# A change to a kernel

A Trainium2 kernel in Tile. Each change is traced through the code before it is run; then its result is given, and at the end why.

## The inputs

From the reference program:

~~~python
D_MODEL = 2048
BATCH = 1
SEQ = 512
DEPTH = 2
N_META = 16
CHUNK = 128
NORM_EPS = 1e-6
HEAD_NORM_EPS = 1e-5
S5_WIDTH = D_MODEL // 2
S5_GROUP_SIZE = 16
S5_GROUPS = S5_WIDTH // S5_GROUP_SIZE
S5_STATE = 64
MLSTM_WIDTH = 3 * D_MODEL // 2
MLSTM_HEADS = 8
MLSTM_HEAD_DIM = MLSTM_WIDTH // MLSTM_HEADS
MLSTM_CONV = 4
QKV_BLOCK = 4
AB_INNER = S5_WIDTH + MLSTM_WIDTH
AB_IN = 2 * AB_INNER
SSD_INNER = 2 * D_MODEL
SSD_HEAD_DIM = 64
SSD_HEADS = SSD_INNER // SSD_HEAD_DIM
SSD_STATE = 128
SSD_GROUPS = 8
SSD_HPG = SSD_HEADS // SSD_GROUPS
SSD_CONV = 4
SSD_CONV_DIM = SSD_INNER + 2 * SSD_GROUPS * SSD_STATE
SSD_IN = SSD_INNER + SSD_CONV_DIM + SSD_HEADS
N_EVEN = (DEPTH + 1) // 2
N_ODD = DEPTH // 2
kernel_name = 'hybrid_s5_mlstm_ssd_meta'
F32 = jnp.float32
_first_inputs = setup_inputs
_narrow_inputs = setup_inputs
~~~

The reference program's inputs, by name, type and shape:

~~~text
x: float32 [1, 512, 2048]
meta_tokens: float32 [16, 2048]
ab_norm: float32 [1, 2048]
ab_w_in: float32 [1, 2048, 8192]
s5_lambda_re: float32 [1, 64, 64]
s5_lambda_im: float32 [1, 64, 64]
s5_log_dt: float32 [1, 64]
s5_b_re: float32 [1, 64, 64, 16]
s5_b_im: float32 [1, 64, 64, 16]
s5_c_re: float32 [1, 64, 16, 64]
s5_c_im: float32 [1, 64, 16, 64]
s5_d: float32 [1, 1024]
s5_glu_w: float32 [1, 1024, 1024]
s5_glu_b: float32 [1, 1024]
ml_conv_w: float32 [1, 4, 3072]
ml_conv_b: float32 [1, 3072]
ml_wq: float32 [1, 768, 4, 4]
ml_wk: float32 [1, 768, 4, 4]
ml_wv: float32 [1, 768, 4, 4]
ml_w_gate: float32 [1, 9216, 16]
ml_b_gate: float32 [1, 16]
ml_norm: float32 [1, 3072]
ml_skip: float32 [1, 3072]
ab_w_out: float32 [1, 4096, 2048]
ssd_norm: float32 [1, 2048]
ssd_w_in: float32 [1, 2048, 10304]
ssd_conv_w: float32 [1, 4, 6144]
ssd_conv_b: float32 [1, 6144]
ssd_dt_bias: float32 [1, 64]
ssd_a_log: float32 [1, 64]
ssd_d: float32 [1, 64]
ssd_gnorm: float32 [1, 4096]
ssd_w_out: float32 [1, 4096, 2048]
final_norm: float32 [2048]
~~~

## The kernel

This version passes the check below. Parts that the changes do not touch are left out, as marked.

~~~python
import math
from contextlib import ExitStack
import numpy as np
import concourse.bass as bass
import concourse.tile as tile
from concourse import mybir
from concourse._compat import with_exitstack
from concourse.masks import make_identity
F32 = mybir.dt.float32
F32R = mybir.dt.float32r
AF = mybir.ActivationFunctionType
ALU = mybir.AluOpType
AX = mybir.AxisListType
PSUM = bass.MemoryType.PSUM
DRAM = bass.MemoryType.DRAM
D_MODEL, SEQ, N_META = 2048, 512, 16
T = SEQ + N_META
KD = D_MODEL // 128
HALF = T // 2
FULL = ((0, HALF), (HALF, HALF))
REAL = ((N_META, SEQ),)
RMS_EPS, HEAD_EPS = 1e-6, 1e-5
S5_W, S5_TILES = 1024, 8
ML_W, ML_HEADS, ML_HD, ML_TILES = 3072, 8, 384, 24
PARTS = ((0, 256), (256, 272))
ML_TB = ((0, 128), (128, 128), (256, 128), (384, 128), (512, 16))
SSD_IN, SSD_H, SSD_G = 4096, 64, 8
CHUNKS = ((0, 16), (16, 128), (144, 128), (272, 128), (400, 128))
# ... lines 29 to 31 left out
PI_IN = float(np.nextafter(np.float32(math.pi), np.float32(0)))
ROUND = 12582912.0
GELU_C = math.sqrt(2.0 / math.pi)
@with_exitstack
def hybrid_trunk(ctx: ExitStack, tc: tile.TileContext, io, out):
    nc = tc.nc
    V, S, G, PE = nc.vector, nc.scalar, nc.gpsimd, nc.tensor
    def tt(out, a, b, op, eng=None):
        (eng or V).tensor_tensor(out=out, in0=a, in1=b, op=op)
    def mul(out, a, b):
        tt(out, a, b, ALU.mult)
    def add(out, a, b):
        tt(out, a, b, ALU.add)
    def sub(out, a, b):
        tt(out, a, b, ALU.subtract)
    def ts(out, a, s1, op0, s2=None, op1=None):
        if op1 is None:
            V.tensor_scalar(out=out, in0=a, scalar1=s1, scalar2=None, op0=op0)
        else:
            V.tensor_scalar(out=out, in0=a, scalar1=s1, scalar2=s2, op0=op0, op1=op1)
    def stt(out, a, s, b, op0, op1):
        V.scalar_tensor_tensor(out=out, in0=a, scalar=s, in1=b, op0=op0, op1=op1)
    def act(out, a, func, **kw):
        S.activation(out=out, in_=a, func=func, **kw)
    def move(out, a):
        nc.sync.dma_start(out=out, in_=a)
    def mm(o, w, x, start, stop):
        PE.matmul(o, lhsT=w, rhs=x, start=start, stop=stop)
    cp = ctx.enter_context(tc.tile_pool(name="consts", bufs=1))
    wp = ctx.enter_context(tc.tile_pool(name="weights", bufs=1))
    xp = ctx.enter_context(tc.tile_pool(name="xhl", bufs=KD))
    zp = ctx.enter_context(tc.tile_pool(name="conv", bufs=1))
    dp = ctx.enter_context(tc.tile_pool(name="spill", bufs=1, space=DRAM))
    psg = ctx.enter_context(tc.tile_pool(name="psg", bufs=3, space=PSUM))
    psp = ctx.enter_context(tc.tile_pool(name="psp", bufs=2, space=PSUM))
    pss = ctx.enter_context(tc.tile_pool(name="pss", bufs=1, space=PSUM))
    def pair():
        return psp.tile([128, 2, 512], F32, tag="p", name="p")
    def single():
        return pss.tile([128, 512], F32, tag="s", name="s")
    ident = cp.tile([128, 128], F32, name="ident")
    make_identity(nc, ident)
    mask = cp.tile([128, 128], F32, name="mask")
    G.memset(mask, 1.0)
    ones_r = cp.tile([128, 128], F32R, name="ones_r")
# ... lines 77 to 80 left out
    eps = cp.tile([128, 1], F32, name="eps")
    G.memset(eps, RMS_EPS)
    def param(name, shape):
        t = cp.tile(shape, F32, name=name)
        move(t, io[name])
        return t
    g0 = param("g0", [128, KD])
    def wload(src, n=1024, pool=None, ahead=True, bufs=3):
        raw = wp.tile([128, 1024], F32, tag="wraw", bufs=3, name="wraw")
        h, l = ((pool or wp).tile([128, 1024], F32R, tag=t, bufs=bufs, name=t) for t in ("wh", "wl"))
        with tc.high_priority(offset=1000 if ahead else 0):
            nc.sync.dma_start(out=raw[:, :n], in_=src)
            S.copy(h[:, :n], raw[:, :n])
            sub(l[:, :n], raw[:, :n], h[:, :n].bitcast(F32))
        return h, l
    def split(dst, src, scale=None):
        h, l = dst[:, 0], dst[:, 1]
        if scale is None:
            S.copy(h, src)
            sub(l, src, h.bitcast(F32))
        else:
            act(h, src, AF.Identity, scale=scale)
            stt(l, src, scale, h.bitcast(F32), ALU.mult, ALU.subtract)
    def banks(cols):
        return [psg.tile([128, 512], F32, tag="g", name="g") for _ in cols]
    def gemm(srcs, xs, evac, cols=FULL, m=128, nk=8, ws={}):
        ps = banks(cols)
        total = len(srcs) * nk * 3
        cnt = [0] * len(cols)
        for ci, src in enumerate(srcs):
            h, l = ws[0, ci] if (0, ci) in ws else wload(src, nk * m)
            for hf in range(len(cols)) if ci % 2 == 0 else reversed(range(len(cols))):
                c0, cn = cols[hf]
                for k in range(nk):
# ... lines 115 to 118 left out
        with tc.high_priority(offset=1500):
            for hf, (c0, cn) in enumerate(cols):
                evac(hf, c0, cn, ps[hf][:m, :cn])
    def gemms(srcs, xs, evacs, pss, cols=FULL, nk=8, ws={}):
        last = len(srcs[0]) * nk - 1
        for ci in range(len(srcs[0])):
            hl = [ws[j, ci] if (j, ci) in ws else wload(s[ci], nk * 128) for j, s in enumerate(srcs)]
            for k in range(nk):
# ... lines 127 to 135 left out
    def rstd_of(dst, ps, scale, tmp):
        act(tmp, ps, AF.Sqrt, scale=scale, bias=eps[:dst.shape[0]])
        V.reciprocal(out=dst, in_=tmp)
    def silu2(dst, a, th):
        act(th, a, AF.Tanh, scale=0.5)
        stt(dst, th, 1.0, a, ALU.add, ALU.mult)
    def col_sums(parts, a, h, l):
        S.copy(h, a)
        tt(l, a, h.bitcast(F32), ALU.subtract, G)
        for ps, c0, cn in parts:
            for n, x in enumerate((h, l)):
                mm(ps, ones_r, x[:, c0:c0 + cn], n == 0, n == 1)
    def halves(ap):
        return ap.rearrange("p (a b) -> p a b", a=2)
    rstd = cp.tile([128, T], F32, name="rstd")
    xs = []
    def sum_sq(acc, sq, first):
        if first:
            V.tensor_copy(out=acc, in_=sq)
        else:
            add(acc, acc, sq)
    def w0(m):
        return [io["w0"][m, :, c * 1024:(c + 1) * 1024] for c in range(2)]
    dcol = cp.tile([128, 15, 8], F32, name="dcol")
    p1 = ExitStack()
    cs5 = p1.enter_context(tc.tile_pool(name="s5c", bufs=1, reuse_waits="tile"))
    NT = 32
    lr = cs5.tile([128, NT], F32, name="lr")
    li = cs5.tile([128, NT], F32, name="li")
    dt = cs5.tile([128, NT], F32, name="dt")
    s5_d = cs5.tile([128, S5_TILES], F32, name="s5_d")
    def st(nm):
        return cs5.tile([128, NT], F32, name=nm)
    r, th, k_, sn, cs, t0, t1 = (st(x) for x in ("r", "th", "k_", "sn", "cs", "t0", "t1"))
    ar, ai, den, qr, qi = (st(x) for x in ("ar", "ai", "den", "qr", "qi"))
    ec = cs5.tile([128, 10, NT], F32, name="ec")
    es = cs5.tile([128, 10, NT], F32, name="es")
    nes = cs5.tile([128, 10, NT], F32, name="nes")
    def cmul(orr, oi, a, b, c, d, u, v):
        mul(u, a, c)
        mul(v, b, d)
        sub(orr, u, v)
        mul(u, a, d)
        mul(v, b, c)
        add(oi, u, v)
# ... lines 181 to 220 left out
    with tc.tile_pool(name="xin", bufs=KD) as ip:
        ws = {}
        def first_weights(j, ci, parts):
            pool = ip if ci else wp
            raw = wp.tile([128, 1024], F32, tag="wraw", bufs=3, name="wraw")
            h, l = (pool.tile([128, 1024], F32R, tag=t, bufs=3, name=t) for t in ("wh", "wl"))
            ws[j, ci] = h, l
            for a, b in parts:
                move(raw[:, a:b], first[j][ci][:, a:b])
                yield
                S.copy(h[:, a:b], raw[:, a:b])
                sub(l[:, a:b], raw[:, a:b], h[:, a:b].bitcast(F32))
                yield
        def early(k):
            xr = ip.tile([128, T], F32, tag="xr", name="xr")
            move(xr, io["hT"][:, k, :])
            yield
            x = xp.tile([128, 2, T], F32R, tag="x", name="x")
            split(x, xr, g0[:, k:k + 1])
            xs.append(x)
            xrs.append(xr)
            yield
        xrs = []
        pieces = ((0, 256), (256, 1024))
# ... lines 245 to 254 left out
        for xr in xrs:
            sqs.append(ip.tile([128, T], F32, tag="sq", bufs=KD, name="sq"))
# ... lines 257 to 260 left out
        s5_params()
        first_ps = [banks(FULL)] + [[p[:, 0], p[:, 1]] for p in (pair(), pair())]
        gemms(first, xs, (), first_ps, ws=ws)
        ss = [psg.tile([128, 512], F32, tag="g", name="g"), single()]
        tmp = ip.tile([128, T], F32, tag="sq", bufs=KD, name="sq")
        for hf, (c0, cn) in enumerate(FULL):
            mm(ss[hf][:, :cn], ones, acc[:, c0:c0 + cn], True, True)
            with tc.high_priority(offset=1500):
                rstd_of(rstd[:, c0:c0 + cn], ss[hf][:, :cn], 1.0 / D_MODEL, tmp[:, c0:c0 + cn])
    def scaled(dst, off=0):
        return lambda hf, c0, cn, p: mul(dst[:, off + c0:off + c0 + cn], p, rstd[:dst.shape[0], c0:c0 + cn])
    def scale_first(n, evac):
        for hf, (c0, cn) in enumerate(FULL):
            evac(hf, c0, cn, first_ps[n][hf][:, :cn])
    xcD = dp.tile([128, ML_TILES, T], F32, name="xcD")
    vD = dp.tile([128, ML_HEADS, 5, ML_HD], F32, name="vD")
    gD = dp.tile([128, S5_TILES, T], F32, name="gD")
    yD = dp.tile([128, 32, T], F32, name="yD")
    zD = dp.tile([128, 32, T], F32, name="zD")
    rowD = dp.tile([ML_HEADS, 2, T], F32, name="rowD")
    o1D = dp.tile([128, KD, T], F32, name="o1D")
    o2D = dp.tile([128, KD, T], F32, name="o2D")
    hD = dp.tile([128, KD, T], F32, name="hD")
    sp = p1.enter_context(tc.tile_pool(name="s5", bufs=1, reuse_waits="tile"))
    mp = p1.enter_context(tc.tile_pool(name="ml1", bufs=1, reuse_waits="tile"))
    def bc(col, n):
        return col.to_broadcast([128, n])
    def s5_tables(i):
        tab = sp.tile([128, 4, 2, HALF], F32, tag="tab", bufs=2, name="tab")
        tmp = sp.tile([128, 4, 32], F32, tag="tmp", bufs=1, name="tmp")
# ... lines 291 to 293 left out
        for n in range(9):
            p = 1 << n
            w = min(p, HALF - p)
            c, s = tab[:, :, 0, 0:w], tab[:, :, 1, 0:w]
            c2, s2 = tab[:, :, 0, p:p + w], tab[:, :, 1, p:p + w]
# ... lines 299 to 305 left out
            else:
                e = ec[:, n, q].unsqueeze(2).to_broadcast([128, 4, w])
                f = es[:, n, q].unsqueeze(2).to_broadcast([128, 4, w])
                for o, x, y, op in ((c2, s, f, ALU.subtract), (s2, s, e, ALU.add)):
                    tt(o, c, e if o is c2 else f, ALU.mult, G)
                    tt(tmp[:, :, :w], x, y, ALU.mult, G)
                    tt(o, o, tmp[:, :, :w], op, G)
        return tab
    def s5_maps(i):
        b = sp.tile([128, 2, 128], F32, tag="braw", bufs=1, name="braw")
        move(b, io["s5_b"][:, i])
        c = sp.tile([128, 2, 128], F32, tag="craw", bufs=2, name="craw")
        move(c, io["s5_c"][:, i])
        q = slice(4 * i, 4 * i + 4)
        bb = sp.tile([128, 2, 4, 3, 32], F32, tag="bbar", bufs=1, name="bbar")
        u = sp.tile([128, 2, 128], F32, tag="btmp", bufs=1, name="btmp")
        r4 = lambda a: a.rearrange("p (a b) -> p a b", a=4)
        e = qr[:, q].unsqueeze(2).to_broadcast([128, 4, 32])
        f = qi[:, q].unsqueeze(2).to_broadcast([128, 4, 32])
        cmul(bb[:, 0, :, 0], bb[:, 1, :, 0], r4(b[:, 0]), r4(b[:, 1]), e, f, r4(u[:, 0]), r4(u[:, 1]))
        for a in range(2):
            S.copy(bb[:, a, :, 1:3], bb[:, a, :, 0:1].to_broadcast([128, 4, 2, 32]))
        G.tensor_scalar(out=c[:, 1], in0=c[:, 1], scalar1=-1.0, scalar2=None, op0=ALU.mult)
        return bb, c
    def s5_rows(bb):
        ps = pair()
        for a in range(2):
            for k in range(4):
                PE.transpose(out=ps[:96, a, 128 * k:128 * k + 128], in_=bb[:, a, k].rearrange("p r c -> p (r c)"), identity=ident)
        bt = sp.tile([96, 2, 512], F32R, tag="bt", bufs=2, name="bt")
        S.copy(bt, ps[:96])
        sub(bt[64:96], ps[64:96], bt[64:96].bitcast(F32))
        return bt
    def s5_inputs(u, hf):
        c0, cn = FULL[hf]
        hl = sp.tile([128, 2, HALF], F32R, tag="hl", bufs=1, name="hl")
        split(hl, u[:, c0:c0 + cn])
        us = sp.tile([96, 4, HALF], F32R, tag="us", bufs=2, name="us")
        for q in range(4):
            rows = slice(32 * q, 32 * q + 32)
            for n, a in enumerate((0, 1, 0)):
                S.copy(us[32 * n:32 * n + 32, q], hl[rows, a].bitcast(F32))
        return us
    def s5_main(i, u, bt, c, tab, us):
        zl = sp.tile([128, 2, 4], F32, tag="zl", bufs=2, name="zl")
        carry = sp.tile([128, 2, 4], F32, tag="carry", bufs=2, name="carry")
        def out_map(yps, left):
            for n in range(2):
                for q, x in left:
                    PE.matmul(yps[32 * q:32 * q + 32, :HALF], lhsT=c[:, n, 32 * q:32 * q + 32], rhs=x[:, n], start=n == 0, stop=n == 1, tile_position=(0, 32 * q))
        def finish(yps, c0, cn):
            y = sp.tile([128, HALF], F32, tag="y", bufs=2, name="y")
            y2 = sp.tile([128, HALF], F32, tag="y2", bufs=1, name="y2")
            stt(y, u[:, c0:c0 + cn], s5_d[:, i:i + 1], yps[:, :cn], ALU.mult, ALU.add)
            act(y2, y, AF.Square, scale=math.sqrt(0.044715))
            stt(y2, y2, 1.0, y, ALU.add, ALU.mult)
            act(y2, y2, AF.Tanh, scale=GELU_C)
            stt(y, y2, 1.0, y, ALU.add, ALU.mult)
            move(gD[:, i, c0:c0 + cn], y)
        left, yps = [], None
        for hf, (c0, cn) in enumerate(FULL):
            for q in range(4):
                j = 4 * i + q
                if len(left) == 4:
                    out_map(yps, left)
                    left = []
                if q == 0:
                    if hf:
                        finish(yps, *FULL[0])
                    yps = single()
                bu = pair()
                for a in range(2):
                    mm(bu[:, a, :cn], bt[:, a, 128 * q:128 * q + 128], us[:, q], True, True)
                if hf == 0 and q == 2:
                    us_next = s5_inputs(u, 1)
                p1_ = sp.tile([128, 2, HALF], F32, tag="p1_", bufs=1, name="p1_")
                p2_ = sp.tile([128, 2, HALF], F32, tag="p2_", bufs=1, name="p2_")
                x = sp.tile([128, 2, HALF], F32, tag="x", bufs=4, name="x")
                z = sp.tile([128, 2, HALF], F32, tag="z", bufs=1, name="z")
                cc, sc = tab[:, q], tab[:, q, ::-1]
                mul(p1_, bu[:, :, :cn], cc)
                mul(p2_, bu[:, :, :cn], sc)
                add(p1_[:, 0], p1_[:, 0], p1_[:, 1])
                sub(p2_[:, 0], p2_[:, 1], p2_[:, 0])
                for a, src in ((0, p1_), (1, p2_)):
                    V.tensor_tensor_scan(out=z[:, a], data0=bc(r[:, j:j + 1], HALF), data1=src[:, 0],
                                         initial=0.0 if hf == 0 else carry[:, a, q:q + 1], op0=ALU.mult, op1=ALU.add)
                if hf == 0:
                    S.copy(zl[:, :, q], z[:, :, HALF - 1])
                mul(p1_, z, cc)
                mul(p2_, z, sc)
                sub(x[:, 0], p1_[:, 0], p1_[:, 1])
                add(x[:, 1], p2_[:, 0], p2_[:, 1])
                left.append((q, x))
                yield
            if hf == 0:
                us = us_next
                tq = sp.tile([128, 2, 4], F32, tag="tq", bufs=2, name="tq")
                j4 = slice(4 * i, 4 * i + 4)
                cmul(carry[:, 0], carry[:, 1], zl[:, 0], zl[:, 1], ec[:, 9, j4], es[:, 9, j4], tq[:, 0], tq[:, 1])
        out_map(yps, left)
        finish(yps, *FULL[1])
    cw = mp.tile([128, ML_TILES, 4], F32, name="cw")
    move(cw, io["ml_cw"])
    cb = mp.tile([128, ML_TILES], F32, name="cb")
    move(cb, io["ml_cb"])
    wqkv = mp.tile([128, 288], F32, name="wqkv")
    move(wqkv, io["ml_wc"])
    wvm = mp.tile([128, ML_TILES], F32, name="wvm")
    V.tensor_reduce(out=wvm, in_=wqkv.rearrange("p (k a j) -> p k a j", a=3, j=4)[:, :, 2], axis=AX.X, op=ALU.add)
    ts(wvm, wvm, 1.0 / ML_HD, ALU.mult)
    vgs = []
    def vg_():
        if not vgs:
            vgs.append(pair())
        return vgs[0]
    gacc = mp.tile([128, 5, 40], F32, name="gacc")
    G.memset(gacc, 0.0)
    def conv_silu(xf, w, b, dst, twice=False):
        acc = zp.tile([128, T], F32, tag="acc", bufs=2, name="acc")
        with tc.high_priority(offset=1000):
            act(acc, xf[:, 3:], AF.Identity, scale=w[:, 3:4], bias=b)
            for k in (2, 1, 0):
                stt(acc, xf[:, k:k + T], w[:, k:k + 1], acc, ALU.mult, ALU.add)
            if twice:
                silu2(dst, acc, dst)
            else:
                act(dst, acc, AF.Silu)
    def ml_in(h, kt):
        mt = 3 * h + kt
        xf = mp.tile([128, T + 3], F32, tag="xf", bufs=3, name="xf")
        G.memset(xf[:, 0:3], 0.0)
        if mt == 0:
            scale_first(1, scaled(xf, 3))
        else:
            gemm(w0(16 + mt), xs, scaled(xf, 3))
        xc = mp.tile([128, T], F32, tag="xc", bufs=3, name="xc")
        conv_silu(xf, cw[:, mt], cb[:, mt:mt + 1], xc)
        move(xcD[:, mt], xc)
        return xf, xc
    def ml_maps(h):
        wg = mp.tile([128, 36, 16], F32, tag="wg", bufs=1, name="wg")
        move(wg, io["ml_wg"][:, h])
        wv = mp.tile([128, 3, 145], F32, tag="wv", bufs=1, name="wv")
        move(wv[:, :, 0:128], io["ml_wv"][:, 3 * h:3 * h + 3])
        G.tensor_copy(out=wv[:, :, 128], in_=wvm[:, 3 * h:3 * h + 3])
        wc = wqkv[:, 36 * h:36 * h + 36].unsqueeze(2).to_broadcast([128, 36, 16])
        tt(wg, wg, wc, ALU.mult, G)
        w4 = wg.rearrange("p (a j) g -> p a j g", j=4)
        tt(w4[:, :, 0:2], w4[:, :, 0:2], w4[:, :, 2:4], ALU.add, G)
        gw = mp.tile([128, 3, 40], F32, tag="gw", bufs=1, name="gw")
        G.memset(gw, 0.0)
        w5 = wg.rearrange("p (k a j) g -> p k a j g", a=3, j=4)
        tt(wv[:, :, 129:145], w5[:, :, 2, 0], w5[:, :, 2, 1], ALU.add, G)
        tt(w5[:, :, 0, 0:2], w5[:, :, 0, 0:2], w5[:, :, 1, 0:2], ALU.add, G)
        tt(w5[:, :, 0, 0], w5[:, :, 0, 0], w5[:, :, 0, 1], ALU.add, G)
        for lo in (0, 8):
            G.tensor_copy(out=gw[:, :, 4 * lo:4 * lo + 8], in_=w5[:, :, 0, 0, lo:lo + 8])
        return wv, gw
    def ml_gates(h, xcs, gw):
        vg = vg_()
        for kt in range(3):
            for hf, (c0, cn) in enumerate(PARTS):
                PE.matmul(vg[64 * hf:64 * hf + 40, 1, :cn], lhsT=gw[:, kt], rhs=xcs[kt][:, c0:c0 + cn],
                          start=h == 0 and kt == 0, stop=False, tile_position=(0, 64 * hf))
    def ml_values(h, xfs, wv, js):
        vg = vg_()
        for j in js:
            s0, sn_ = ML_TB[j]
            for kt in range(3):
                mm(vg[:sn_, 0, 145 * kt:145 * kt + 145], xfs[kt][:, 3 + s0:3 + s0 + sn_], wv[:, kt], True, True)
            v3 = vg[:sn_, 0, 0:435].rearrange("p (k c) -> p k c", k=3)
            red = mp.tile([128, 17], F32, tag="red", bufs=2, name="red")
# ... lines 479 to 482 left out
            vc = mp.tile([128, 3, 128], F32, tag="vc", bufs=2, name="vc")
# ... lines 484 to 499 left out
    def gate2(n):
        z = zp.tile([128, T], F32, tag="acc", bufs=2, name="acc")
        s2 = zp.tile([128, T], F32, tag="s2", bufs=2, name="s2")
        if n == 0:
            scale_first(2, scaled(z))
        else:
            gemm(w0(8 + n if n < 8 else 32 + n), xs, scaled(z))
        with tc.high_priority(offset=1000):
            act(s2, z, AF.Silu)
            move(zD[:, n], s2)
    cols = {}
    def gate_rows():
        vg = vg_()
        for j, (s0, sn_) in enumerate(ML_TB):
            hf = j // 2 if j < 4 else 1
            c0 = PARTS[hf][0]
            PE.matmul(vg[64 * hf:64 * hf + 40, 1, s0 - c0:s0 - c0 + sn_], lhsT=gacc[:sn_, j], rhs=ident[:sn_, :sn_],
                      start=False, stop=j in (1, 4), tile_position=(0, 64 * hf))
        yield
        def rows(tag):
            return mp.tile([8, T], F32, tag=tag, bufs=3, name=tag)
        igrow = sp.tile([8, T], F32, tag="u", bufs=2, name="u")
        bg = mp.tile([128, 1], F32, name="bg")
# ... lines 523 to 525 left out
        for hf, (c0, cn) in enumerate(PARTS):
            b0 = 64 * hf
            act(igrow[:, c0:c0 + cn], vg[b0:b0 + 8, 1, :cn], AF.Identity, bias=bg[b0:b0 + 8])
            act(fg[:, c0:c0 + cn], vg[b0 + 32:b0 + 40, 1, :cn], AF.Identity, bias=bg[b0 + 32:b0 + 40])
        yield
        l1p = log1p_exp_neg_abs(lambda: rows("xc"), fg)
        yield
        lfrow = fg
        stt(lfrow, fg, 0.0, l1p, ALU.min, ALU.subtract)
        keep = rows("xf")
        G.memset(keep, 1.0)
        for s0, _ in ML_TB:
# ... lines 538 to 548 left out
        sub(ib, igrow, b)
        yield
        dl = mp.tile([8, 10], F32, name="dl")
        dps = psg.tile([128, 512], F32, tag="g", name="g")
        n = 0
        for j, (s0, sn_) in enumerate(ML_TB):
            for i in range(j, 5):
                seg = mp.tile([8, 128], F32, tag="seg", bufs=2, name="seg")
                if i == j:
                    V.tensor_copy(out=seg[:, :sn_], in_=ib[:, s0:s0 + sn_])
                else:
                    prev = ML_TB[i - 1]
                    tot = b[:, prev[0] + prev[1] - 1:prev[0] + prev[1]]
                    if i == j + 1:
                        V.tensor_copy(out=dl[:, j:j + 1], in_=tot)
                    else:
                        add(dl[:, j:j + 1], dl[:, j:j + 1], tot)
                    ts(seg[:, :sn_], ib[:, s0:s0 + sn_], dl[:, j:j + 1], ALU.add)
                PE.transpose(out=dps[:sn_, 8 * n:8 * n + 8], in_=seg[:, :sn_], identity=ident[:8, :8])
                cols[j, i] = n
                n += 1
        V.tensor_copy(out=dcol[:, 0:14].rearrange("p a b -> p (a b)"), in_=dps[:, 0:112])
        V.tensor_copy(out=dcol[:16, 14], in_=dps[:16, 112:120])
    def s5_in(i):
        u = sp.tile([128, T], F32, tag="u", bufs=2, name="u")
        if i == 0:
            scale_first(0, scaled(u))
        else:
            gemm(w0(i), xs, scaled(u))
        return u
    def s5_prepare(i):
        tab = s5_tables(i)
        yield
        bb, c = s5_maps(i)
        yield
        bt = s5_rows(bb)
        u = s5_u[i]
        us = s5_inputs(u, 0)
        yield s5_main(i, u, bt, c, tab, us)
    pre = s5_prepare(0)
    next(pre)
    s5_u = {0: s5_in(0)}
    head0 = ml_in(0, 0)
    gate2(0)
    next(pre)
    s5 = [next(pre)]
    def step():
        for g in s5:
            next(g, None)
    zs = list(range(1, 32))
    per = (4, 3, 3, 3, 3, 2, 2, 9)
    for i in range(8):
        mine = [zs.pop(0) for _ in range(per[i])]
        def more():
            if mine:
                gate2(mine.pop(0))
        xfs, xcs = [], []
        if i < 7:
            pre = s5_prepare(i + 1)
            next(pre)
        for kt in range(3):
            xf, xc = ml_in(i, kt) if i or kt else head0
            xfs.append(xf)
            xcs.append(xc)
            if kt == 0:
                wv, gw = ml_maps(i)
            step()
            s5 = s5[-1:]
        if i < 7:
            s5_u[i + 1] = s5_in(i + 1)
        else:
            more()
        step()
        ml_gates(i, xcs, gw)
        ml_values(i, xfs, wv, (0, 1))
        more()
        step()
        ml_values(i, xfs, wv, (2, 3, 4))
        if i < 7:
            next(pre)
        more()
        step()
        if i == 7:
            tail = gate_rows()
            next(tail)
        more()
        step()
        if i < 7:
            nxt = next(pre)
        else:
            next(tail)
        more()
        step()
        if i < 7:
            s5.append(nxt)
    for _ in tail:
        more()
        step()
    while mine:
        more()
        step()
    step()
    p1.close()
    op_ = ExitStack()
    op = op_.enter_context(tc.tile_pool(name="out0", bufs=1, reuse_waits="tile"))
    p2 = ExitStack()
    hp = p2.enter_context(tc.tile_pool(name="ml2", bufs=1, reuse_waits="tile"))
    gp1 = op.tile([128, KD], F32, name="gp1")
    move(gp1, io["g1"])
    nw = hp.tile([128, ML_TILES], F32, name="nw")
    move(nw, io["ml_nw"])
    sk = hp.tile([128, ML_TILES], F32, name="sk")
    move(sk, io["ml_sk"])
    W_AT = (0, 400, 800, 128, 0)
    v16 = hp.tile([128, ML_HD], F32, name="v16")
    w16 = [hp.tile([128, 16], F32, name=f"w16_{n}") for n in range(2)]
    for x in (v16, *w16):
        G.memset(x, 0.0)
    def ml_head2(h):
        xc = hp.tile([128, 3, T], F32, tag="xc3", bufs=2, name="xc3")
        move(xc, xcD[:, 3 * h:3 * h + 3])
        wt = hp.tile([128, 3, 2, 128], F32, tag="wt2", name="wt2")
        move(wt, io["ml_wt"][:, 3 * h:3 * h + 3])
        ae = hp.tile([128, 2, T], F32, tag="ae", bufs=1, name="ae")
        move(ae, rowD[h:h + 1].to_broadcast([128, 2, T]))
        def values():
            v = hp.tile([128, 2, ML_HD], F32, tag="v", name="v")
            move(v[:, 0], vD[:, h, 0])
            move(v[:, 1], vD[:, h, 3])
            move(v16[:16], vD[:16, h, 4])
            vhl = hp.tile([128, 2, 3, ML_HD], F32R, tag="vhl", name="vhl")
            raw = wp.tile([128, 1024], F32, tag="wraw", bufs=3, name="wraw")
            raw = raw[:, :2 * ML_HD].rearrange("p (a b) -> p a b", a=2)
            move(raw, vD[:, h, 1:3])
            for r_, x in ((v[:, 0:1], vhl[:, :, 0:1]), (raw, vhl[:, :, 1:3])):
                S.copy(x[:, 0], r_)
                sub(x[:, 1], r_, x[:, 0].bitcast(F32))
            return v, vhl
        mps = single()
        for kt in range(3):
            mm(mps[:, 128 * kt:128 * kt + 128], wt[:, kt, 1], wt[:, kt, 0], True, True)
        mw = hp.tile([128, 2, 384], F32R, tag="mw", name="mw")
        split(mw, mps[:, :384], ML_HD ** -0.5)
        xs_ = hp.tile([128, 2, 3 * T], F32R, tag="xs_", name="xs_")
        split(xs_, xc.rearrange("p a b -> p (a b)"))
        xs_ = xs_.rearrange("p a (k t) -> p a k t", k=3)
        w = hp.tile([128, 1072], F32, tag="w", name="w")
        wr = hp.tile([128, 272], F32, tag="wr", bufs=2, name="wr")
        wz = w16[h % 2]
        def at(j, c0, cn):
            if j in (1, 2) or j == 0 and c0 >= 128:
                o = W_AT[j] + c0 - max(128, ML_TB[j][0])
                return w[:, o:o + cn]
            o = W_AT[j] + c0 - ML_TB[j][0] if j else c0
            return wz[:16, o:o + cn] if j == 4 else wr[:, o:o + cn]
        for j, (s0, sn_) in enumerate(ML_TB):
            for i in range(j, 5):
                o = at(j, *ML_TB[i])
                t0_, tn = ML_TB[i]
                act(o, ae[:sn_, 0, t0_:t0_ + tn], AF.Exp, bias=dcol[:sn_, cols[j, i], h:h + 1])
                if i == j:
                    G.affine_select(out=o, in_=o, pattern=[[1, tn]], compare_op=ALU.is_ge,
                                    fill=0.0, base=0, channel_multiplier=-1)
        v, vhl = values()
        yield
        kp = hp.tile([128, 3, 2, 384], F32R, tag="kp", name="kp")
        kr = hp.tile([128, 3, T - 384], F32, tag="kr", name="kr")
        for kt in range(3):
            ps = pair()
            for hf, (c0, cn) in enumerate(FULL):
                for n, (a, b) in enumerate(((0, 0), (0, 1), (1, 0))):
                    mm(ps[:, hf, :cn], mw[:, a, 128 * kt:128 * kt + 128], xs_[:, b, kt, c0:c0 + cn], n == 0, n == 2)
            split(kp[:, kt, :, :HALF], ps[:, 0, :HALF])
            split(kp[:, kt, :, HALF:], ps[:, 1, :384 - HALF])
            S.copy(kr[:, kt], ps[:, 1, 384 - HALF:HALF])
        yield
        def score(ps, j, c0, cn):
            s0, sn_ = ML_TB[j]
            if j < 3:
                ops = [(kp[:, kt, a, s0:s0 + sn_], xs_[:, b, kt, c0:c0 + cn]) for kt in range(3) for a, b in ((0, 0), (0, 1), (1, 0))]
            else:
                ops = [(kr[:, kt, s0 - 384:s0 - 384 + sn_], xc[:, kt, c0:c0 + cn]) for kt in range(3)]
            for n, (l, r_) in enumerate(ops):
                mm(ps, l, r_, n == 0, n == len(ops) - 1)
            for a, n in ((c0, 128), (128, c0 + cn - 128)) if c0 == 0 else ((c0, cn),):
                mul(at(j, a, n), at(j, a, n), ps[:, a - c0:a - c0 + n])
# ... lines 735 to 739 left out
        score(pb[:, 1, :272], 2, 256, 272)
        pc = single()
        score(pc[:, :144], 3, 384, 144)
        score(pc[:16, 144:160], 4, 512, 16)
        ws = hp.tile([128, 400], F32, tag="ws", name="ws")
# ... lines 745 to 747 left out
        whl = hp.tile([128, 2, 1152], F32R, tag="kp", name="kp")
        for a, b in ((0, 400), (400, 800), (800, 1072)):
            S.copy(whl[:, 0, a:b], w[:, a:b])
            tt(whl[:, 1, a:b], w[:, a:b], whl[:, 0, a:b].bitcast(F32), ALU.subtract, G)
        yield
        dps = pair()
        mm(dps[:, 0, :128], ones, wr[:, :128], True, True)
# ... lines 755 to 757 left out
        dd = hp.tile([128, T], F32, tag="dd", bufs=2, name="dd")
        for hf, (c0, cn) in enumerate(PARTS):
# ... lines 760 to 762 left out
        def weighted(ps, e):
            e_ = slice(128 * e, 128 * e + 128)
            for j in range(3):
                a = max(ML_TB[j][0], 128) - 128
                for n, (p, q) in enumerate(((0, 0), (0, 1), (1, 0))):
                    mm(ps[:, 0, a:400], vhl[:, p, j, e_], whl[:, q, W_AT[j]:W_AT[j] + 400 - a], j == 0 and n == 0, False)
            mm(ps[:, 0, 256:400], v[:, 1, e_], wr[:, 128:272], False, False)
            mm(ps[:, 0, 384:400], v16[:, e_], wz, False, True)
            mm(ps[:, 1, :128], v[:, 0, e_], wr[:, :128], True, True)
        nm = hp.tile([128, 3, T], F32, tag="nm", bufs=1, name="nm")
        sqa = zp.tile([128, T], F32, tag="acc", bufs=2, name="acc")
        for e in range(3):
            ps = pair()
            weighted(ps, e)
            sq = hp.tile([128, T], F32, tag="sq", bufs=1, name="sq") if e else sqa
# ... lines 778 to 780 left out
            if e:
                add(sqa, sqa, sq)
        yield
        ps = pair()
        col_sums([(ps[:, hf, :cn], c0, cn) for hf, (c0, cn) in enumerate(FULL)], sqa,
                 hp.tile([128, T], F32R, tag="sq", bufs=1, name="sq"), zp.tile([128, T], F32R, tag="acc", bufs=2, name="acc"))
        stt(halves(dd), ps[:, :, :HALF], 1.0 / ML_HD, halves(dd), ALU.mult, ALU.add)
        ts(dd, dd, 1e-34, ALU.max)
        act(dd, dd, AF.Sqrt)
        V.reciprocal(out=dd, in_=dd)
        for e in range(3):
            s2 = zp.tile([128, T], F32, tag="s2", bufs=2, name="s2")
# ... lines 793 to 797 left out
    def heads():
        gens = [ml_head2(h) for h in range(ML_HEADS)] + [iter(())]
        for h in range(ML_HEADS + 1):
            old, new = gens[h - 1] if h else iter(()), gens[h]
            for c in "onfnoffnf":
                if c == "f":
                    next(fill, None)
                else:
                    next(new if c == "n" else old, None)
    gb = op.tile([128, 8], F32, name="gb")
    move(gb, io["glu_b"])
    ts(gb, gb, 0.5, ALU.mult)
    gs, ya = [], []
    def gate_in():
        for i in range(8):
            raw = op.tile([128, T], F32, tag="yst", bufs=2, name="yst")
            move(raw, gD[:, i])
            g = xp.tile([128, 2, T], F32R, tag="x", name="x")
            split(g, raw)
            gs.append(g)
    def s5_gate():
        for i in range(8):
            th = op.tile([128, T], F32, tag="sg", bufs=1, name="sg")
            gemm([io["wg"][i]], gs, lambda hf, c0, cn, p: act(th[:, c0:c0 + cn], p, AF.Tanh, scale=0.25, bias=gb[:, i:i + 1]))
            raw = op.tile([128, T], F32, tag="yst", bufs=2, name="yst")
            move(raw, gD[:, i])
            stt(th, th, 1.0, raw, ALU.add, ALU.mult)
            s2 = op.tile([128, T], F32, tag="yst", bufs=2, name="yst")
            move(s2, zD[:, i])
            stt(th, th, 0.25, s2, ALU.mult, ALU.mult)
            y = xp.tile([128, 2, T], F32R, tag="x", name="x")
            split(y, th)
            ya.append(y)
            yield
    def y_tile(pool, tag, yd, k, n):
        raw = wp.tile([128, 1024], F32, tag="wraw", bufs=3, name="wraw")
        move(raw[:, :n], yd[:, k])
        y = pool.tile([128, 2, T], F32R, tag=tag, name=tag)
        with tc.high_priority(offset=1000):
            split(y[:, :, :n], raw[:, :n])
        return y
    def wo(w, m, k0, k1, n):
        return [w[m, :, 128 * k:128 * (k + n)] for k in range(k0, k1, n)]
    def out_steps(op, w, ys, k0, nk, cols, src, dst, between=lambda m: None, beside=1, ws={}, upto=KD):
        n = sum(c for _, c in cols)
        todo = list(range(upto))
        while todo:
            ms = [todo.pop(0) for _ in range(beside)]
            rs = []
            for _ in ms:
                res = op.tile([128, T], F32, tag="res", bufs=2, name="res")
                move(res[:, :n], src(_))
                rs.append(res)
            def evac(res):
                return lambda hf, c0, cn, p: add(res[:, c0:c0 + cn], p, res[:, c0:c0 + cn])
            if beside == 1:
                gemm(wo(w, ms[0], k0, k0 + len(ys), nk), ys, evac(rs[0]), cols=cols, nk=nk, ws=ws)
            else:
                gemms([wo(w, _, k0, k0 + len(ys), nk) for _ in ms], ys, [evac(r_) for r_ in rs], [banks(cols) for _ in ms], cols=cols, nk=nk, ws=ws)
                beside = 1
            ws = {}
            for _, r_ in zip(ms, rs):
                dst(_, r_)
                between(_)
            yield
    def out_part(*a, **kw):
        for _ in out_steps(*a, **kw):
            pass
    yb, yc = [], []
    def load_b(m):
        if m >= 6:
            yb.append(y_tile(xp, "x", yD, 8 + len(yb), T))
    late = []
    def load_c(m):
        if late:
            yc.append(y_tile(late[0], "y2", yD, 20 + len(yc), T))
    def fillers():
        for n in range(len(zs)):
            gate2(zs.pop(0))
            yield
        gate_in()
        yield from s5_gate()
        yield from out_steps(op, io["wo0"], ya, 0, 8, FULL, lambda m: io["hT"][:, m], lambda m, r_: move(o1D[:, m], r_), lambda m: len(yb) < 8 and load_b(m))
        ws = {(0, 0): wload(wo(io["wo0"], 0, 8, 20, 6)[0], 768)}
        while len(yb) < 12:
            load_b(KD)
        yield from out_steps(op, io["wo0"], yb, 8, 6, FULL, lambda m: o1D[:, m], lambda m, r_: move(o2D[:, m], r_), lambda m: [load_c(m) for _ in range(2) if len(yc) < 12], ws=ws)
    fill = fillers()
    heads()
    p2.close()
    p2 = ExitStack()
    late.append(p2.enter_context(tc.tile_pool(name="y2", bufs=12, reuse_waits="tile")))
    for _ in fill:
        pass
    while len(yc) < 12:
        load_c(KD)
    xs1 = []
    acc1 = op.tile([128, T], F32, name="acc1")
    def last0(m, res):
        move(hD[:, m], res)
        x = xp.tile([128, 2, T], F32R, tag="x", name="x")
        split(x, res, gp1[:, m:m + 1])
        xs1.append(x)
        sq = op.tile([128, T], F32, tag="sg", bufs=1, name="sg")
        act(sq, res, AF.Square)
        sum_sq(acc1, sq, m == 0)
    out_part(op, io["wo0"], yc, 20, 6, FULL, lambda m: o2D[:, m], last0)
    ss = pair()
    for hf, (c0, cn) in enumerate(FULL):
        mm(ss[:, hf, :cn], ones, acc1[:, c0:c0 + cn], True, True)
    rstd_of(halves(rstd), ss[:, :, :HALF], 1.0 / D_MODEL, halves(acc1))
    p2.close()
    op_.close()
    xs = xs1
    y1D = dp.tile([128, 32, SEQ], F32, name="y1D")
    cumD = dp.tile([SSD_H, T], F32, name="cumD")
    elD = dp.tile([4, SSD_H], F32, name="elD")
    o1 = ExitStack()
    op1 = o1.enter_context(tc.tile_pool(name="out1", bufs=1, reuse_waits="tile"))
    p3 = ExitStack()
    qp = p3.enter_context(tc.tile_pool(name="ssd", bufs=1, reuse_waits="tile"))
    cw1 = qp.tile([128, 48, 4], F32, name="cw1")
    move(cw1, io["ssd_cw"])
    cb1 = qp.tile([128, 48], F32, name="cb1")
    move(cb1, io["ssd_cb"])
    dsk = qp.tile([128, 32], F32, name="dsk")
    move(dsk, io["ssd_d"])
    ts(dsk, dsk, 0.5, ALU.mult)
    gn = qp.tile([128, 32], F32, name="gn")
    move(gn, io["ssd_gn"])
    ts(gn, gn, 0.5, ALU.mult)
    cumc = qp.tile([128, 5, SSD_H], F32, name="cumc")
    dtc = qp.tile([128, 5, SSD_H], F32, name="dtc")
    decc = qp.tile([128, 4, SSD_H], F32, name="decc")
    elr = qp.tile([128, 4, SSD_H], F32, name="elr")
    def rows1():
        return qp.tile([SSD_H, T], F32, tag="x2", bufs=6, name="x2")
    dtb = qp.tile([SSD_H, 1], F32, name="dtb")
    move(dtb, io["ssd_dtb"])
    na = qp.tile([SSD_H, 1], F32, name="na")
# ... lines 938 to 949 left out
    for s0, _ in CHUNKS:
# ... lines 951 to 954 left out
    el = qp.tile([SSD_H, 4], F32, name="el")
# ... lines 956 to 965 left out
    def w1(m):
        return [io["w1"][m, :, c * 1024:(c + 1) * 1024] for c in range(2)]
    C_COLS = ((12, 258), (270, 258))
    def xbc(m, tag, bufs, cols=FULL):
        xf = qp.tile([128, T + 3], F32, tag="xf", bufs=2, name="xf")
        G.memset(xf[:, 0:3 + cols[0][0]], 0.0)
        gemm(w1(32 + m), xs, lambda hf, c0, cn, p: mul(xf[:, 3 + c0:3 + c0 + cn], p, rstd[:, c0:c0 + cn]), cols=cols)
        o = qp.tile([128, T], F32, tag=tag, bufs=bufs, name=tag)
        conv_silu(xf, cw1[:, m], cb1[:, m:m + 1], o, True)
        return o
    def ssd_group_in(g):
        b = xbc(32 + g, "bc", 4)
        c = xbc(40 + g, "bc", 4, C_COLS)
        x = []
        for i in range(4):
            x.append(xbc(4 * g + i, "x2", 6))
            if g == 0 and i == 3:
                dt_columns()
        return b, c, x
    def dt_columns():
        for src, dst, n in ((cum, cumc, 5), (xd, dtc, 5), (dec, decc, 4)):
            ps = single()
            for c, (s0, sn_) in enumerate(CHUNKS[:n]):
                PE.transpose(out=ps[:sn_, 64 * c:64 * c + 64], in_=src[:, s0:s0 + sn_], identity=ident[:64, :64])
            V.tensor_copy(out=dst[:16, 0], in_=ps[:16, 0:64])
            V.tensor_copy(out=dst[:, 1:n].rearrange("p a b -> p (a b)"), in_=ps[:, 64:64 * n])
    def ssd_group(g, b, c, x, ys):
        hs = slice(8 * g, 8 * g + 8)
        bps = single()
        for n, ch in enumerate((1, 2, 3, 0)):
            s0, sn_ = CHUNKS[ch]
            PE.transpose(out=bps[:sn_, 128 * n:128 * n + 128], in_=b[:, s0:s0 + sn_], identity=ident)
        bt = qp.tile([128, 2, 512], F32R, tag="bt", name="bt")
        split(bt[:, :, :384], bps[:, :384])
        split(bt[:16, :, 384:], bps[:16, 384:])
        cps = single()
        for ch in range(1, 5):
            s0, _ = CHUNKS[ch]
            mm(cps[:, 128 * (ch - 1):128 * ch], b[:, s0:s0 + 128], c[:, s0:s0 + 128], True, True)
        cbm = qp.tile([128, 4, 128], F32, tag="cbm", name="cbm")
        mul(cbm, cps.rearrange("p (a b) -> p a b", a=4), mask.unsqueeze(1).to_broadcast([128, 4, 128]))
        xdt = qp.tile([128, 4, 512], F32, tag="xdt", name="xdt")
        stt_ = qp.tile([128, 4, 512], F32, tag="state", name="state")
        h64 = lambda a: a.rearrange("p (h d) -> p h d", h=8)
        yield
        for ch in range(5):
            s0, sn_ = CHUNKS[ch]
# ... lines 1013 to 1018 left out
            if ch <= 3:
                decx = qp.tile([128, 512], F32, tag="decx", bufs=1, name="decx")
                mul(h64(decx[:sn_]), h64(o), decc[:sn_, ch, hs].unsqueeze(2).to_broadcast([sn_, 8, 64]))
                dech, decl = (qp.tile([128, 512], F32R, tag="dec", bufs=2, name="dec") for _ in range(2))
                S.copy(dech[:sn_], decx[:sn_])
                tt(decl[:sn_], decx[:sn_], dech[:sn_].bitcast(F32), ALU.subtract, G)
                b0 = 128 * ((ch - 1) % 4)
                sps = single()
                for n, (p, q) in enumerate(((0, dech), (0, decl), (1, dech))):
                    mm(sps, bt[:sn_, p, b0:b0 + 128], q[:sn_], n == 0, n == 2)
# ... lines 1029 to 1033 left out
            if ch % 2:
                yield
        yield
        for i in range(4):
            cr = qp.tile([128, 2, 4, 128], F32, tag="cr", bufs=2, name="cr")
# ... lines 1039 to 1041 left out
            w = qp.tile([128, 2, 4, 128], F32, tag="wexp", bufs=2, name="wexp")
# ... lines 1043 to 1053 left out
            ec_ = qp.tile([128, SEQ], F32, tag="ecum", bufs=1, name="ecum")
            act(ec_[0:64], cr[0:64, 0].rearrange("p c t -> p (c t)"), AF.Exp)
            act(ec_[64:128], cr[64:128, 1].rearrange("p c t -> p (c t)"), AF.Exp)
            y = qp.tile([128, SEQ], F32, tag="yss", bufs=5, name="yss")
# ... lines 1058 to 1060 left out
            ys.append(y)
            yield
    def ssd_z(m, z, th):
        gemm(w1(m), xs, lambda hf, c0, cn, p: mul(z, p, rstd[:, c0:c0 + cn]), cols=REAL)
        silu2(z, z, th)
    def ssd_out(g, ys, zs=None):
        sqa = qp.tile([128, SEQ], F32, tag="ysqa", bufs=1, name="ysqa")
        for i in range(4):
            if zs:
                z = zs[i]
            else:
                z = qp.tile([128, SEQ], F32, tag="zr", bufs=1, name="zr")
                ssd_z(4 * g + i, z, qp.tile([128, SEQ], F32, tag="zth", bufs=1, name="zth"))
            y = ys[i]
            mul(y, y, z)
            sq = qp.tile([128, SEQ], F32, tag="zth", bufs=1, name="zth") if i else sqa
            act(sq, y, AF.Square)
            if i:
                add(sqa, sqa, sq)
        yield
        nps = single()
        col_sums([(nps, 0, SEQ)], sqa, *(qp.tile([128, SEQ], F32R, tag=t, bufs=1, name=t) for t in ("zth", "zr")))
        rs = qp.tile([128, SEQ], F32, tag="zth", bufs=1, name="zth")
# ... lines 1084 to 1087 left out
    ALL = ((0, SEQ),)
# ... lines 1089 to 1097 left out
    gf = op1.tile([128, KD], F32, name="gf")
    move(gf, io["gf"])
    zs = [zp.tile([128, T], F32, tag=t, bufs=2, name=t)[:, :SEQ] for t in ("acc", "acc", "s2", "s2")]
    def last_group():
        yield from ssd_group(g, b, c, x, ys)
        yield from ssd_out(g, ys, zs)
        p3.close()
        yield p4.enter_context(tc.tile_pool(name="y2", bufs=16, reuse_waits="tile"))
    group = last_group()
    for i in range(4):
        ssd_z(4 * g + i, zs[i], qp.tile([128, SEQ], F32, tag="zth", bufs=1, name="zth"))
# ... lines 1109 to 1116 left out
    def load_b(m):
        for _ in range(2):
            if not pool2:
                pool2.extend([p] if (p := next(group)) else [])
        while m >= 8 and len(yb) < min(16, 2 * (m - 7)):
            yb.append(y_tile(pool2[0], "y2", y1D, 16 + len(yb), SEQ))
    out_part(op1, io["wo1"], ya, 0, 8, ALL, lambda m: hD[:, m, N_META:], lambda m, r_: move(o1D[:, m, :SEQ], r_[:, :SEQ]), load_b, beside=2, ws=ws)
    ep = p4.enter_context(tc.tile_pool(name="end", bufs=1, reuse_waits="tile"))
    acc2 = ep.tile([128, SEQ], F32, name="acc2")
    ss = pair()
    LAST = KD - 2
    QUART = ((0, 256), (256, 256))
    def last1(m, res, c0=0, cn=SEQ):
        c_ = slice(c0, c0 + cn)
        sq = ep.tile([128, SEQ], F32, tag="osq", bufs=2, name="osq")
# ... lines 1132 to 1139 left out
        if m % 2 == 0 and c0 == 0:
            h2.append(xp.tile([128, 2, T], F32, tag="x", name="x"))
        act(h2[m // 2][:, m % 2, c_], res[:, c_], AF.Identity, scale=gf[:, m:m + 1])
    def o1_of(m):
        return o1D[:, m, :SEQ]
    out_part(op1, io["wo1"], yb, 16, 8, ALL, o1_of, last1, upto=LAST)
    rs, hl = [], []
    for m in range(LAST, KD):
        res = op1.tile([128, T], F32, tag="res", bufs=2, name="res")
# ... lines 1149 to 1151 left out
    for hf, (c0, cn) in enumerate(QUART):
        for m in range(LAST, KD):
            ps = single() if hf and m == LAST else banks(ALL)[0]
            for k, y in enumerate(yb):
                h, l = hl[m - LAST][k // 8]
# ... lines 1157 to 1175 left out
def _tiles(v, n=128):
    return np.ascontiguousarray(v.reshape(-1, n).T)
def _weight(w, m=128):
    k, n = w.shape
    return np.ascontiguousarray(w.reshape(k // 128, 128, n // m, m).transpose(2, 1, 0, 3)).reshape(n // m, 128, -1)
def _blockdiag(w):
    o = np.zeros((24, 32, 4, 32, 4), np.float32)
    i = np.arange(32)
    o[:, i, :, i, :] = w.reshape(24, 32, 4, 4).transpose(1, 0, 2, 3)
    return np.ascontiguousarray(o.reshape(24, 128, 128).transpose(1, 0, 2))
def layout(a):
# ... lines 1187 to 1199 left out
    d["s5_lr"], d["s5_li"] = st(f("s5_lambda_re")[0]), st(f("s5_lambda_im")[0])
    d["s5_dt"] = st(np.repeat(f("s5_log_dt")[0][:, None], 64, 1))
    def states(x):
        o = np.zeros((32, 2, 64, 2, 16), np.float32)
        x = x.reshape(32, 2, 64, 16)
        for g in range(2):
            o[:, g, :, g] = x[:, g]
        return o.reshape(8, 4, 128, 32).transpose(2, 0, 1, 3).reshape(128, 8, 1, 128)
# ... lines 1208 to 1217 left out
    wg = f("ml_w_gate")[0].reshape(3, 8, 3, 32, 4, 16).transpose(3, 1, 2, 0, 4, 5)
    d["ml_wg"] = np.ascontiguousarray(np.broadcast_to(wg[:, None], (32, 4) + wg.shape[1:])).reshape(128, 8, 36, 16)
    bg = np.zeros((40, 1), np.float32)
    b = f("ml_b_gate")[0]
# ... lines 1222 to 1224 left out
    d["ssd_cw"], d["ssd_cb"] = cv(f("ssd_conv_w")[0]), _tiles(f("ssd_conv_b")[0])
    d["ssd_dtb"] = np.ascontiguousarray(f("ssd_dt_bias")[0][:, None])
    d["ssd_al"] = np.ascontiguousarray(f("ssd_a_log")[0][:, None])
    d["ssd_d"] = _tiles(np.repeat(f("ssd_d")[0], 64))
    d["ssd_gn"] = _tiles(f("ssd_gnorm")[0])
    return d
def build(arrays):
    import concourse.bacc as bacc
    nc = bacc.Bacc("TRN2", target_bir_lowering=False, num_devices=1, dynamic_dma_scratch_size=4096)
    io = {n: nc.dram_tensor(f"in_{n}", a.shape, F32, kind="ExternalInput").ap() for n, a in arrays.items()}
    out = nc.dram_tensor("out_0", (128, KD, SEQ), F32, kind="ExternalOutput").ap()
    with tile.TileContext(nc, schedule_with_timeline_sim=True) as tc:
        hybrid_trunk(tc, io, out)
    return nc, {f"in_{n}": a for n, a in arrays.items()}
def kernel(**inputs):
    from concourse.bass_utils import run_bass_kernel_spmd
    nc, arrays = build(layout(inputs))
    r = run_bass_kernel_spmd(nc, [arrays], core_ids=[0])
    o = r.results[0]["out_0"]
    return np.ascontiguousarray(o.transpose(2, 1, 0)).reshape(1, SEQ, D_MODEL)
~~~

## The check

Each version is built for the chip and then run in the instruction-level simulator with its race detector on. The run must end, and the outputs must be finite and agree with the reference within bounds. A version can fail by a data race, a semaphore race, a deadlock, NaN or inf, wrong values, a read of memory that it has not written, or a refusal by the build. The simulator fills memory that was never written with NaN and refuses most reads of bytes that still belong to an earlier tile. Tile gives a tile its slot at its first write; tiles of one tag take their slots in the order in which the code first writes them, while other ready work may be reordered; a deadlock over slots is found when the kernel is built. The race detector takes semaphore waits and drains, with what follows from them, as order. Queue order serves between TensorE's matmuls and transposes, except in the row-tile case below; on another engine it does not order a compute instruction's write after an earlier compute instruction's read, whatever the distance. It also counts as data races, when nothing orders them, two engines on one PSUM bank and 32-partition quadrant, reads included; two matmuls from different row tiles of one tiling mode into one bank and quadrant; and two Pool instructions in which different Q7 cores both read or both write the same 16 partitions, the cores being counted from each operand's start partition. A wait on an engine's compute instruction covers its earlier compute instructions. Most reads of SBUF or PSUM bytes last written under another tensor's name are refused, padding included.

## Change 1, to the kernel above

~~~diff
--- before.py
+++ after.py
@@ -362,17 +362,17 @@
             act(y2, y2, AF.Tanh, scale=GELU_C)
             stt(y, y2, 1.0, y, ALU.add, ALU.mult)
             move(gD[:, i, c0:c0 + cn], y)
-        left, yps = [], None
+        left = []
+        def out_half(hf):
+            yps = single()
+            out_map(yps, left[:4])
+            del left[:4]
+            finish(yps, *FULL[hf])
         for hf, (c0, cn) in enumerate(FULL):
             for q in range(4):
                 j = 4 * i + q
-                if len(left) == 4:
-                    out_map(yps, left)
-                    left = []
-                if q == 0:
-                    if hf:
-                        finish(yps, *FULL[0])
-                    yps = single()
+                if len(left) == 5:
+                    out_half(0)
                 bu = pair()
                 for a in range(2):
                     mm(bu[:, a, :cn], bt[:, a, 128 * q:128 * q + 128], us[:, q], True, True)
@@ -380,7 +380,7 @@
                     us_next = s5_inputs(u, 1)
                 p1_ = sp.tile([128, 2, HALF], F32, tag="p1_", bufs=1, name="p1_")
                 p2_ = sp.tile([128, 2, HALF], F32, tag="p2_", bufs=1, name="p2_")
-                x = sp.tile([128, 2, HALF], F32, tag="x", bufs=4, name="x")
+                x = sp.tile([128, 2, HALF], F32, tag="x", bufs=6, name="x")
                 z = sp.tile([128, 2, HALF], F32, tag="z", bufs=1, name="z")
                 cc, sc = tab[:, q], tab[:, q, ::-1]
                 mul(p1_, bu[:, :, :cn], cc)
@@ -403,8 +403,8 @@
                 tq = sp.tile([128, 2, 4], F32, tag="tq", bufs=2, name="tq")
                 j4 = slice(4 * i, 4 * i + 4)
                 cmul(carry[:, 0], carry[:, 1], zl[:, 0], zl[:, 1], ec[:, 9, j4], es[:, 9, j4], tq[:, 0], tq[:, 1])
-        out_map(yps, left)
-        finish(yps, *FULL[1])
+        yield
+        out_half(1)
     cw = mp.tile([128, ML_TILES, 4], F32, name="cw")
     move(cw, io["ml_cw"])
     cb = mp.tile([128, ML_TILES], F32, name="cb")
@@ -613,7 +613,8 @@
             if kt == 0:
                 wv, gw = ml_maps(i)
             step()
-            s5 = s5[-1:]
+            if kt == 1:
+                s5 = s5[-1:]
         if i < 7:
             s5_u[i + 1] = s5_in(i + 1)
         else:
@@ -647,7 +648,8 @@
     while mine:
         more()
         step()
-    step()
+    for _ in range(2):
+        step()
     p1.close()
     op_ = ExitStack()
     op = op_.enter_context(tc.tile_pool(name="out0", bufs=1, reuse_waits="tile"))
~~~

### Trace

1. Hunks in diff order.
 - Hunk 1: `left = []` is now a list that is only mutated. New `out_half(hf)` takes `single()` (pool `pss`, tag "s", one bank), runs `out_map` on `left[:4]`, deletes them and calls `finish`. The trigger becomes `len(left) == 5`.
 - Hunk 2: tag "x" in pool `sp` goes from 4 to 6 slots of [128, 2, 264] fp32.
 - Hunk 3: the tail of `s5_main` gains a `yield`, then `out_half(1)`.
 - Hunk 4: the trim `s5 = s5[-1:]` runs only at kt == 1.
 - Hunk 5: two closing `step()` calls in place of one.

2. Names. Does `out_half` bind anything wrongly? `left` is never reassigned in `s5_main`, so the closure reads it and `del left[:4]` mutates it without making it local. `yps` is local and passed on; `hf` is a parameter and hides the loop variable. `finish(yps, *FULL[hf])` gives (0, 264) or (264, 264), as before. `out_map(yps, left[:4])` receives its own slice. Names close.

3. Count of `left`.
 - hf 0: q = 0..3 appends (0,x)..(3,x), length 1..4; the test at each top sees 0..3.
 - hf 1, q 0: the test sees 4, no call, and the append makes 5.
 - hf 1, q 1: the test sees 5, so `out_half(0)` maps the four hf-0 tiles and leaves (0,x) of hf 1.
 - q 1, 2, 3 bring the length to 4; the tests at q 2 and q 3 see 2 and 3.
 - After the added yield, `out_half(1)` takes exactly (0..3) of hf 1. No half is mapped twice or mixed.

4. Number of resumptions. The generator has 8 yields in the loop and one more, so `out_half(1)` runs on resumption 10. Steps per head i: three for kt, one after `s5_in`, one after `ml_values` (0,1), one after (2,3,4), then two more: 8. Generator 0 gets 8 in i = 0, and `s5.append(nxt)` then makes [g0, g1]. In i = 1, kt 0, g0 gets resumption 9 (the bare yield) and g1 its first. The trim is skipped at kt 0. At kt 1 g0 gets resumption 10 and ends, then `s5 = s5[-1:]` leaves g1. Heads 1 to 6 repeat this.

5. Is generator 7 finished before `p1.close()`? It is appended at the end of i = 6 and gets 8 steps in i = 7. The tail and `mine` loops can only add steps, and `for _ in range(2)` guarantees resumptions 9 and 10. `next(g, None)` on an ended generator is harmless. All of `gD` is therefore issued before `gate_in` reads it.

6. Slots of "x". Do live tiles exceed 6? Within a head five are live when `out_half(0)` is issued; q 1 then needs a sixth, and four are about to be free. Across heads, the old generator holds four and the new one writes its first at kt 0: five. At kt 1 `for g in s5` runs the old one first, so its four reads precede the new q 1 write in code. Tile `x` number n takes the slot of n-6, and readers of n-6 always come earlier in code: at hf 1 q 1 (sixth tile) nothing need be freed within the head, and at q 2 the mapping of hf-0 tiles has been issued. No slot cycle appears.

7. Tiles kept longer by the delay.
 - `c` (craw, 2 slots): head i-1 reads it until kt 1 of head i; `s5_maps(i+1)` runs at the second `next(pre)`, after `ml_values(i, xfs, wv, (2, 3, 4))`. Already released in code order.
 - `u` (2 slots): head i-1's last read is at kt 1 of i; `s5_in(i+1)` follows kt 2.
 - `tab`, `bt`, `us` are not read by `out_map` or `finish`, so their lifetimes do not change.
 - `y` (2 slots) and `y2` (1) are written and consumed inside `finish`, in the same sequence of calls.

8. Tag "u" in `gate_rows`. `igrow` takes u6's slot; u6's last read is `out_half(1)` at kt 1 of i = 7, before `gate_rows` starts. u7 keeps the other slot until resumption 10, now possibly one `tail` yield later. Lines 538 to 548 are left out; whether one of them uses another `sp` tag is not printed. No printed `finish` operand depends on `gate_rows`, so its work can be scheduled independently of such a writer.

9. The "s" bank. Does another user nest inside? The printed phase-1 uses of `single()` are `ss[1]` before the s5 loop, consumed by `rstd_of`, and now one tile per `out_half`, written by `out_map` and read by the first `stt` of `finish`. Each tile is written, read and released before the next write in code order. The wait that used to go with the earlier `single()` now arises at the first matmul, where Tile assigns the slot. `pair()` counts are untouched: `vg` holds one, `bu` and `s5_rows` share the other.

10. Accumulation in that bank. `out_map` issues n = 0 for four q, then n = 1 for four q. Outputs sit on partitions 32q..32q+31. The Trainium skill's PSUM page says `first_mm` clears a bank × written quadrants, so each q's start leaves the others' bits alone. All four are column tiles of one row position (0, 32q), on which the skill permits sharing a bank. `finish` reads 264 written columns of 128 written partitions. No stale byte is read.

11. Space. "x" grows by 2 × 2112 = 4224 bytes. Phase 1, printed tiles:
 - consts: about 4224; weights 9 × 4096 = 36864; xhl 16 × 4224 = 67584; conv 4 × 2112 = 8448: 117120.
 - s5c: 5792.
 - s5 before: 65696, after: 69920 (tab 16896, bt 8192, us 8448, x 12672, u 4224, the rest 19488).
 - ml1: about 24224.

 Total about 217056, plus omitted tiles. The skill gives 224 KiB = 229376 active; with `dynamic_dma_scratch_size=4096` in place of the 16 KiB carveout, 225280 would remain. The passing SSD phase already prints 117120 + 4288 + about 94816 = 216224, above 208 KiB, so the smaller scratch is indeed what counts. Some 8 KiB remains, less a few hidden small tiles. It fits on the printed figures.

12. Neighbours on the engines. The removed block carried no manual waits; the moved matmuls and `stt` use tracked tiles. Carry and `us = us_next` stay at the end of hf 0, before hf 1 reads them. Operand types are unchanged fp32.

13. Weighing. No printed line yields a race, a slot cycle or a wrong half. The riskiest access is the old head's `out_half(1)` at kt 1, reading `c`, `u` and four `x` while the new head already writes `x`; it is closed by `bufs=6`, by old-before-new order in `step`, and by the trim at kt == 1. The residual doubts are the omitted tiles in the space sum and the hidden lines of `gate_rows`. The forecast is a pass.

Verdict before the run: it passes the check (chance of passing: 90 in 100).

### Result

The version passed the check. It also gave the right result on a Trainium2 chip.

## Why change 1 passed

A near version produced NaN or inf:

~~~text
NonfiniteError: gD_686 has 33792 nan elements, 50%
~~~

From that version to this one:

~~~diff
--- before.py
+++ after.py
@@ -614,5 +614,6 @@
                 wv, gw = ml_maps(i)
             step()
-            s5 = s5[-1:]
+            if kt == 1:
+                s5 = s5[-1:]
         if i < 7:
             s5_u[i + 1] = s5_in(i + 1)
@@ -648,5 +649,6 @@
         more()
         step()
-    step()
+    for _ in range(2):
+        step()
     p1.close()
     op_ = ExitStack()
~~~

The place most easily broken is the end of each old generator. The new `yield` before `out_half(1)` makes `s5_main` finish on resumption 10: eight yields in the loop, one more, then the tail. Head i supplies 8 steps, so generators 0 to 6 need two more from the next head, at kt 0 and kt 1. `if kt == 1:` before `s5 = s5[-1:]` keeps the old generator in the list for both.

The near version trims at kt 0. The old generator gets resumption 9, the bare `yield`, and is dropped, so `out_half(1)` never runs and `finish` never issues `move(gD[:, i, c0:c0 + cn], y)` for columns 264 to 527. The message fits: one `gD[:, i]` holds 128 × 528 = 67584 elements and the missing half 128 × 264 = 33792, 50%. The reader is likely `move(raw, gD[:, i])` in `gate_in`, probably at i = 0; the message names only the tensor. The deciding rules are the code's yield count and the check's NaN fill of unwritten memory.

Generator 7 was not the cause: after its 8 steps the `tail` and `mine` loops alone give at least four more.

The trace in hindsight. One sentence of step 9 is false: the wait for the "s" bank did not use to go with the earlier `single()` call, because Tile gives a slot at the first write, and before the change too that was the first matmul of `out_map`. Nothing in the forecast rests on it, and the other steps hold. Step 4 decided it: resumption 10 falls at kt 1, before the trim; step 5 covered the last head. Recounting gives the same figures: `left` of length 5 at hf 1, q 1; 69920 bytes for s5 and 217056 in all printed. Step 5 could have gone further: `mine` holds 9 and five `more()` calls precede the `tail` loop, so `range(2)` is not what completes generator 7. The pass settles the two doubts that rested on left-out lines, the hidden tiles in the space sum of step 11 and the hidden lines of `gate_rows` in step 8. The chip run gave the right result too.

To carry over. When a change adds a yield or moves work behind the last one in a generator advanced by hand, count the resumptions up to its end and check that the line dropping it comes after the last one needed.
